# A change to a kernel

A Trainium2 kernel in Tile. Each change is traced through the code before it is run; then its result is given, and at the end why.

## The inputs

From the reference program:

~~~python
D_MODEL = 1024
BATCH = 1
SEQ = 2048
DEPTH = 1
DEC_BATCH = 1
DEC_SEQ = 64
PAST_LEN = 1024
CHUNK = 64
D_POOL = D_MODEL // 2
N_POOL_GROUPS = 4
POOL_GROUP = D_POOL // N_POOL_GROUPS
POOL_WINDOWS = (2, 4, 8, 16)
POOL_BUF = max(POOL_WINDOWS) - 1
D_LSTM = D_MODEL - D_POOL
N_HEADS = 4
HEAD_DIM = D_LSTM // N_HEADS
D_MIX = D_POOL + D_LSTM
D_IN = D_POOL + 4 * D_LSTM + 2 * N_HEADS
D_FF = 2816
CONV_W = 3
CONV_BUF = CONV_W - 1
EPS = 1e-6
kernel_name = 'hymba_pool_mlstm_convffn_stream'
_drawn_inputs = setup_inputs
def setup_inputs(seed: int = 0) -> dict:
    key = jax.random.key(seed)
    ks = jax.random.split(key, 32)
    f32 = jnp.float32
    nrm = lambda k, s, sc: jax.random.normal(k, s, f32) * sc
    b_i = nrm(ks[0], (DEPTH, N_HEADS), 0.1)
    b_f = jnp.linspace(3.0, 6.0, N_HEADS, dtype=f32)[None, :] + nrm(ks[1], (DEPTH, N_HEADS), 0.1)
    return {
        'x_prompt': nrm(ks[2], (BATCH, SEQ, D_MODEL), 1.0),
        'x_sample': nrm(ks[3], (DEC_BATCH, DEC_SEQ, D_MODEL), 1.0),
        'state_pool': nrm(ks[4], (DEPTH, DEC_BATCH, POOL_BUF, D_POOL), 1.0),
        'state_mlstm_C': nrm(ks[5], (DEPTH, DEC_BATCH, N_HEADS, HEAD_DIM, HEAD_DIM), 0.1),
        'state_mlstm_n': nrm(ks[6], (DEPTH, DEC_BATCH, N_HEADS, HEAD_DIM), 0.1),
        'state_mlstm_m': jax.random.uniform(ks[7], (DEPTH, DEC_BATCH, N_HEADS), f32, 0.0, 1.0),
        'state_conv': nrm(ks[8], (DEPTH, DEC_BATCH, CONV_BUF, 2 * D_FF), 1.0),
        'c_prompt': nrm(ks[9], (BATCH, D_MODEL), 1.0),
        'c_sample': nrm(ks[10], (DEC_BATCH, D_MODEL), 1.0),
        'w_ada': nrm(ks[11], (DEPTH, D_MODEL, 6 * D_MODEL), 0.5 * D_MODEL ** -0.5),
        'b_ada': nrm(ks[12], (DEPTH, 6 * D_MODEL), 0.01),
        'g_norm1': 1.0 + nrm(ks[13], (DEPTH, D_MODEL), 0.05),
        'w_in': nrm(ks[14], (DEPTH, D_MODEL, D_IN), D_MODEL ** -0.5),
        'b_gate': jnp.concatenate([b_i, b_f], -1),
        'w_pool': nrm(ks[15], (DEPTH, N_POOL_GROUPS, POOL_GROUP, POOL_GROUP), POOL_GROUP ** -0.5),
        's_pool': 1.0 + nrm(ks[16], (DEPTH, D_POOL), 0.05),
        'g_head': 1.0 + nrm(ks[17], (DEPTH, D_LSTM), 0.05),
        'w_out': nrm(ks[18], (DEPTH, D_MIX, D_MODEL), D_MIX ** -0.5),
        'g_norm2': 1.0 + nrm(ks[19], (DEPTH, D_MODEL), 0.05),
        'w_up': nrm(ks[20], (DEPTH, D_MODEL, 2 * D_FF), D_MODEL ** -0.5),
        'w_conv': nrm(ks[21], (DEPTH, CONV_W, 2 * D_FF), CONV_W ** -0.5),
        'b_conv': nrm(ks[22], (DEPTH, 2 * D_FF), 0.01),
        'w_down': nrm(ks[23], (DEPTH, D_FF, D_MODEL), D_FF ** -0.5),
        'g_final': 1.0 + nrm(ks[24], (D_MODEL,), 0.05),
    }
def setup_inputs(seed=0):
    import zlib
    import numpy as np
    out = dict(_drawn_inputs(seed))
    spreads = {}
    factors = {'state_pool': 3.271,
     'state_mlstm_m': 7.52,
     's_pool': 5.561,
     'g_head': 8.0,
     'b_conv': 34.177,
     'state_conv': 4.354}
    for name, (base, spread) in spreads.items():
        noise = np.random.default_rng([zlib.crc32(name.encode()), seed]).standard_normal(out[name].shape)
        drawn = base * np.exp(spread * noise) if base else spread * noise
        out[name] = __import__('jax').numpy.asarray(drawn.astype(out[name].dtype))
    for name, factor in factors.items():
        out[name] = (out[name] * factor).astype(out[name].dtype)
    return out
~~~

## The kernel

This version passes the check below. Parts that the changes do not touch are left out, as marked.

~~~python
from contextlib import ExitStack
import numpy as np
import concourse.bass as bass
import concourse.tile as tile
from concourse import mybir
from concourse._compat import with_exitstack
F32 = mybir.dt.float32
F32R = mybir.dt.float32r
AF = mybir.ActivationFunctionType
ALU = mybir.AluOpType
PSUM = bass.MemoryType.PSUM
DRAM = bass.MemoryType.DRAM
# ... lines 13 to 50 left out
def tile_layer(ctx: ExitStack, tc: tile.TileContext, xT, vecs, cst, rst, w_mod, w_ada, c_rows, w_qkou, w_v, w_pool,
# ... lines 52 to 54 left out
    cp = ctx.enter_context(tc.tile_pool(name="cp", bufs=1))
    wp = ctx.enter_context(tc.tile_pool(name="wp", bufs=WB))
    large, small, third = [ctx.enter_context(tc.tile_pool(name=nm, bufs=b, space=PSUM))
# ... lines 58 to 63 left out
    dr = ctx.enter_context(tc.tile_pool(name="dr", bufs=1, space=DRAM))
# ... lines 65 to 68 left out
    rctx, actx = ExitStack(), ExitStack()
    fctx = ctx.enter_context(ExitStack())
    sp = rctx.enter_context(tc.tile_pool(name="sp", bufs=5, side="right"))
    gap = rctx.enter_context(tc.tile_pool(name="gap", bufs=1, side="right"))
    gap = gap.tile([P, 56], F32, tag="gap", name="gap")
    mx = rctx.enter_context(tc.tile_pool(name="mx", bufs=KD, side="right"))
    hp = actx.enter_context(tc.tile_pool(name="hp", bufs=KD))
    sm = actx.enter_context(tc.tile_pool(name="sm", bufs=2))
# ... lines 77 to 99 left out
    live = [0]
# ... lines 101 to 103 left out
    x0, c0 = [[t[:, i * GT:(i + 1) * GT] for t in [big(mx.tile([P, 2, TMAX], F32R, tag="mx", name=f"mx{k}"))
                                                  for k in range(4)] for i in range(2)] for _ in range(2)]
# ... lines 106 to 130 left out
        return wp.tile([P, WN], F32, tag="raw", name="raw", bufs=RB)
# ... lines 132 to 182 left out
    for g in range(NG):
# ... lines 184 to 188 left out
        o.segs = [(0, GT, 0)] + ([(GT, TMAX, 1)] if o.last else [])
# ... lines 190 to 192 left out
        for bi, (lo, hi) in enumerate(o.blks):
            for (a, b, s) in o.segs:
# ... lines 195 to 249 left out
        held = None
# ... lines 251 to 287 left out
        u.at = pos[0]
# ... lines 289 to 368 left out
            if at == 4 and not quiet and not spare:
                tick(3)
            if spare and at in (1, 3, 4, 6):
                tick(1)
        for i in (1, 3):
            tick(i)
        for gen in list(bg[2]):
            if next(gen, 0) == 0:
                bg[2].remove(gen)
    def hl_tile(k):
        return hp.tile([P, 2, TMAX], F32R, tag="hl", name=f"hl{k}")
    def mx_tile(k):
        return mx.tile([P, 2, TMAX], F32R, tag="mx", name=f"mx{k}")
    def split(dst, src, w):
        act.activation(dst[:, 0, :w], src, AF.Copy)
        dve.tensor_tensor(out=dst[:, 1, :w], in0=src, in1=dst[:, 0, :w].bitcast(F32), op=ALU.subtract)
    def sq_acc(ssum, src, T, first):
        if first:
            act.activation(ssum[:, :T], src, AF.Square)
        else:
            s = scr()
            act.activation(s[:, :T], src, AF.Square)
            dve.tensor_tensor(out=ssum[:, :T], in0=ssum[:, :T], in1=s[:, :T], op=ALU.add)
    def ssum_tile():
        return sp.tile([P, TMAX], F32, tag="ssum", name="ssum", bufs=1)
    def rstd_cols(sums, o, out):
        ps = m2_ps()
        for ti, (lo, n, s) in enumerate(o.chunks):
            for i, t in enumerate(sums):
                pe.matmul(ps[:n, ti:ti + 1], t[:, lo:lo + n], ones[:, 0:1], start=(i == 0), stop=(i == len(sums) - 1))
        for (a, b, n, s) in o.tsegs:
            dve.tensor_scalar(out=out[:n, a:b], in0=ps[:n, a:b], scalar1=1.0 / D, scalar2=EPS,
                              op0=ALU.mult, op1=ALU.add)
            pool.tensor_tensor(out=out[:n, a:b], in0=out[:n, a:b], in1=half[:n, :b - a], op=ALU.pow)
    def rstd_rows(ssum, o, out, done):
        pt, R = m2_ps(), scr()
        for ti, (lo, n, s) in enumerate(o.chunks):
            c, d = ti % 4 * 32, ti // 4 * P
            pe.matmul(pt[c:c + 32, d:d + n], ones[:, 0:32], ssum[:, lo:lo + n], start=True, stop=True)
        dve.tensor_copy(R[:, :P], pt[:, :P])
        if o.last:
            dve.tensor_copy(R[:32, P:P + TS], pt[:32, P:P + TS])
        yield
        pt = m2_ps()
        pe.transpose(pt[:, :P], R[:, :P], ident)
        if o.last:
            pe.transpose(pt[:TS, P:P + 32], R[:32, P:P + TS], ident[:32, :32])
        pv = pt.rearrange("p (c t) -> p c t", t=32)
        for (a, b, n, s) in o.tsegs:
            dve.tensor_scalar(out=out[:n, a:b], in0=pv[:n, a:b, 0], scalar1=1.0 / D, scalar2=EPS,
                              op0=ALU.mult, op1=ALU.add)
            pool.tensor_tensor(out=out[:n, a:b], in0=out[:n, a:b], in1=half[:n, :b - a], op=ALU.pow)
        done.append(1)
    def bcast(rs, o, box):
        rb = sp.tile([P, TMAX], F32, tag="rb", name="rb", bufs=1)
        dg = scr()
        dh = sp.tile([P, TMAX], F32R, tag="scr", name="dh")
        dl = sp.tile([P, TMAX], F32R, tag="scr", name="dl")
        for (a, b, n, s) in o.tsegs:
            lo = a * P
            w = (b - a) * n
            v = dg[:n, lo:lo + w].rearrange("p (t c) -> p t c", c=n)
            dve.tensor_tensor(out=v, in0=ident[:n, :n].unsqueeze(1).broadcast_to([n, b - a, n]),
                              in1=rs[:n, a:b].unsqueeze(2).broadcast_to([n, b - a, n]), op=ALU.mult)
            act.activation(dh[:n, lo:lo + w], dg[:n, lo:lo + w], AF.Copy)
            dve.tensor_tensor(out=dl[:n, lo:lo + w], in0=dg[:n, lo:lo + w], in1=dh[:n, lo:lo + w].bitcast(F32),
                              op=ALU.subtract)
        yield
        yield
        for (a, b, n, s) in o.tsegs:
            lo = a * P
            w = (b - a) * n
            ps = m2_ps()
            pe.matmul(ps[:, :w], ones_r[:n, :], dh[:n, lo:lo + w], start=True, stop=False)
            pe.matmul(ps[:, :w], ones_r[:n, :], dl[:n, lo:lo + w], start=False, stop=True)
            act.activation(rb[:, lo:lo + w], ps[:, :w], AF.Copy)
        box.append(rb)
        yield
    def modulate(dst, x, k, rb, G, sh, o):
        t = scr()
        for (a, b, s) in o.segs:
            dve.scalar_tensor_tensor(out=t[:, a:b], in0=x[:, a:b], scalar=G[:, k, s:s + 1], in1=rb[:, a:b],
                                     op0=ALU.mult, op1=ALU.mult)
            act.activation(dst[:, 0, a:b], t[:, a:b], AF.Identity, bias=sh(k, s))
            dve.scalar_tensor_tensor(out=dst[:, 1, a:b], in0=t[:, a:b], scalar=sh(k, s),
                                     in1=dst[:, 0, a:b].bitcast(F32), op0=ALU.add, op1=ALU.subtract)
    x2d = dr.tile([KD, P, NTOK], F32, tag="x2d", name="x2d")
    h2d = dr.tile([KD, P, FT], F32, tag="h2d", name="h2d")
    Bd = dr.tile([len(BN), 4, P, 2, FH], F32, tag="Bd", name="Bd")
    RS2 = cp.tile([P, NCH], F32, tag="RS2", name="RS2")
    pool.memset(RS2, 0.0)
    RF = cp.tile([P, 6], F32, tag="RF", name="RF")
    pool.memset(RF, 0.0)
    def load_x(k, o):
        x = scr()
        nc.sync.dma_start(out=x[:, :o.T], in_=xT[k, :, o.t0:o.t0 + o.T])
        return x
    def norm_apply(o, box, h):
        xs = [big(hl_tile(k)) for k in range(KD)]
        for k, x in enumerate(xs):
            nc.sync.dma_start(out=x[:, :o.T], in_=xT[k, :, o.t0:o.t0 + o.T])
        yield
        for k, x in enumerate(xs):
            d = hl_tile(k)
            modulate(d, x, k, box[0], G1, sh1, o)
            h.append(d)
            if k != 3:
                yield
    def stat2(o, ssum):
        out = RS2[:, 4 * o.g:4 * o.g + len(o.chunks)]
        for _ in range(12):
            yield
        rstd_cols([ssum], o, out)
        yield
    def outproj(o, mix, between):
        order = [4, 5, 6, 7, 3, 2, 1, 0]
        ssum = None if o.last else ssum_tile()
        now = Urgent(nc.vector)
        nx = [load_x(n, o) for n in (0, 1)]
        for rows in [(0, 1)] + [(n,) for n in range(2, KD)]:
            xs = nx
            Ws = [Row() for _ in rows]
            pss = [[mm_ps() for _ in o.blks] for _ in rows]
            if len(rows) == 1:
                gemm(pss[0], Ws[0], mix, o, order=order, ups=(4,))
            else:
                for W, ps in zip(Ws, pss):
                    gemm(ps, W, mix, o, ks=order[:6], order=order)
                quiet.clear()
                for W, ps in zip(Ws, pss):
                    gemm(ps, W, mix, o, ks=order[6:], order=order, late=1)
            nx = [load_x(rows[-1] + 1, o)] if rows[-1] + 1 < KD else []
            for n, x, ps in zip(rows, xs, pss):
                for (bi, pa, pb, a, b, s) in o.pieces:
                    now.scalar_tensor_tensor(out=x[:, a:b], in0=ps[bi][:, pa:pb], scalar=gt1(n, s), in1=x[:, a:b],
                                             op0=ALU.mult, op1=ALU.add)
                nc.sync.dma_start(out=x2d[n, :, o.t0:o.t0 + o.T], in_=x[:, :o.T])
            if rows[0] == 0:
                between()
                if o.last:
                    ssum = fscr("ssum")
            for n, x in zip(rows, xs):
                sq_acc(ssum, x[:, :o.T], o.T, n == 0)
        if o.last:
            bg[0].append(stat2(o, ssum))
        else:
            side.append(rstd_rows(ssum, o, RS2[:, 4 * o.g:4 * o.g + len(o.chunks)], []))
    fgroups = []
    for g in range(NFG):
        o = Grp()
        o.g, o.t0, o.T = g, g * FT, FT
        o.last = g == NFG - 1
        o.segs = [(0, TP - o.t0, 0), (TP - o.t0, FT, 1)] if o.last else [(0, FT, 0)]
        o.pieces = [(i, max(a, i * FH) - i * FH, min(b, i * FH + FH) - i * FH, max(a, i * FH), min(b, i * FH + FH), s)
                    for i in range(2) for (a, b, s) in o.segs if max(a, i * FH) < min(b, i * FH + FH)]
        fgroups.append(o)
    B = []
    def fscr(dt=F32):
        if dt in ("rb", "ssum"):
            return spare[0].tile([P, FT], F32, tag=dt, name=dt)
        return spare[0].tile([P, FT], dt, tag="fscr", name="fscr", bufs=4)
    spare = []
    class Sums:
        def __init__(self):
            self.tiles = {}
        def make(self, nm, j):
# ... lines 535 to 619 left out
        after = dict(B11=[(b11, b12, b11)], B22=[(b12, b22, b12), (b22, b22, b11)], T1=[(b21, b21, b22)])
# ... lines 621 to 670 left out
    if True:
        a1 = actx.enter_context(tc.tile_pool(name="a1", bufs=1))
        a2 = actx.enter_context(tc.tile_pool(name="a2", bufs=2))
# ... lines 674 to 903 left out
        ET = mybir.EngineType
# ... lines 905 to 964 left out
        def gate_rows(o, gt, cols):
# ... lines 966 to 997 left out
            for (a, b, s) in o.segs:
# ... lines 999 to 1066 left out
        def lstm(o, hd, qko, va, cols, mix):
# ... lines 1068 to 1071 left out
            at = a2.tile([P, TMAX], F32, tag="at", name="at")
# ... lines 1073 to 1145 left out
            sf = sm.tile([P, 5], F32, tag="sf", name="sf")
            for (a, b, n, s) in o.tsegs:
                den = nd[:n, a:b, 128]
                dve.tensor_tensor(out=sf[:n, a:b], in0=den, in1=den, op=ALU.mult)
                dve.tensor_tensor(out=sf[:n, a:b], in0=sf[:n, a:b], in1=CL[:n, a:b, 2, hd], op=ALU.max)
                dve.scalar_tensor_tensor(out=sf[:n, a:b], in0=sf[:n, a:b], scalar=EPS, in1=sq[:n, a:b],
                                         op0=ALU.mult, op1=ALU.add)
                pool.tensor_tensor(out=sf[:n, a:b], in0=sf[:n, a:b], in1=half[:n, :b - a], op=ALU.pow)
                hs = nd[:n, a:b, 0:128]
                dve.tensor_tensor(out=hs, in0=hs, in1=sf[:n, a:b].unsqueeze(2).broadcast_to([n, b - a, P]),
                                  op=ALU.mult)
            def end():
                hp = scr()
                for (a, b, n, s) in o.tsegs:
                    lo, w = a * P, (b - a) * n
                    ph = m2_ps() if o.last else mm_ps()
                    for ti in range(a, b):
                        c0 = (ti - a) * n
                        pe.transpose(ph[:, c0:c0 + n], nd[:n, ti, 0:128], ident[:n, :n])
                    act.activation(hp[:, lo:lo + w], ph[:, :w], AF.Copy, scale=GH[:, hd:hd + 1])
                dve.scalar_tensor_tensor(out=hp[:, :T], in0=th[:, :T], scalar=1.0, in1=hp[:, :T],
                                         op0=ALU.add, op1=ALU.mult)
                split(mix, hp[:, :T], T)
            if hd < NH - 1:
                ends.append(end)
            else:
                for _ in range(5 - len(o.segs)):
                    yield
                end()
            yield
        def poolmix(o, gi, ps, mix):
            act, dve = Urgent(nc.scalar), Urgent(nc.vector)
            w = 2 << gi
            u = a1.tile([P, UE], F32, tag="u", name="u")
            s1 = a1.tile([P, UE], F32, tag="s1", name="s1")
            s2 = a1.tile([P, UE], F32, tag="s2", name="s2")
            E = UE if o.last else 16 + GT
            pool.tensor_copy(u[:, 0:16], UH[:, 0, gi, :])
            uo = (16, GT + 32)
            for (bi, pa, pb, a, b, s) in o.pieces:
                d0 = uo[s] + a - (GT if s else 0)
                act.activation(u[:, d0:d0 + b - a], ps[bi][:, pa:pb], AF.Copy)
            if o.last:
                pool.tensor_copy(u[:, 16 + GT:32 + GT], UH[:, 1, gi, :])
                pool.tensor_copy(PO[:, 0, gi, :], u[:, GT + 1:GT + 16])
                pool.tensor_copy(PO[:, 1, gi, :], u[:, UE - 15:UE])
            else:
                pool.tensor_copy(UH[:, 0, gi, :], u[:, GT:GT + 16])
            cur, sh, st = u, 1, 1
            bufs = [s1, s2]
            for i in range(gi + 1):
                nx = bufs[i % 2]
                dve.tensor_tensor(out=nx[:, st:E], in0=cur[:, st:E], in1=cur[:, st - sh:E - sh], op=ALU.add)
                cur = nx
                sh *= 2
                st += sh
            yield
            df = scr()
            for (a, b, s) in o.segs:
                d0 = uo[s]
                n = b - a
                if o.g == 0:
                    dve.tensor_tensor(out=df[:, 0:16], in0=cur[:, 16:32],
                                      in1=C[:, C_CNT + 16 * gi:C_CNT + 16 * gi + 16], op=ALU.mult)
                    dve.tensor_tensor(out=df[:, 0:16], in0=df[:, 0:16], in1=u[:, 16:32], op=ALU.subtract)
                    a, d0, n = 16, 32, n - 16
                dve.scalar_tensor_tensor(out=df[:, a:b], in0=cur[:, d0:d0 + n], scalar=1.0 / w, in1=u[:, d0:d0 + n],
                                         op0=ALU.mult, op1=ALU.subtract)
            split(mix, df[:, :o.T], o.T)
            yield
        def nothing():
            pass
        def leave():
            drain(1, 2, 3, 4)
            nc.sync.dma_start(out=o_pool, in_=PO)
            nc.sync.dma_start(out=o_C[:, 0], in_=SP[0])
            nc.sync.dma_start(out=o_C[:, 1], in_=SN)
            nc.sync.dma_start(out=o_m[0], in_=M[:, GT:GT + 1])
            nc.sync.dma_start(out=o_m[1], in_=M[:, TMAX + 1:TMAX + 2])
            actx.close()
# ... lines 1226 to 1231 stand in the diff
                bg[4].append(weight_sums())
            if o.g > 0:
                bg[3].append(ada(2 + o.g))
            if o.g == 0:
                with tc.manual_schedule(engines={ET.PE, ET.Activation, ET.DVE, ET.Pool}):
                    ps_v = first()
                    dve.tensor_copy(M[:, GT + 1:GT + 2], RV[:, 2:3])
                    dve.tensor_scalar(out=GH, in0=V[:, V_GH:V_GH + NH], scalar1=0.5, scalar2=None, op0=ALU.mult)
# ... lines 1240 to 1245 stand in the diff
            if o.g == 0:
                t = scr()
                nc.sync.dma_start(out=t[:P, :NH], in_=cst[:P, NCST + 512:NCST + 512 + NH])
                dve.tensor_copy(E_r, t[:P, :NH])
            if o.g == 0:
                bg[3].append(ada(2, quarter))
            if o.last:
                xs = [t[:, j * FH:(j + 1) * FH] for t in [big(mx_tile(k)) for k in range(4)] for j in range(3)]
            elif o.g:
                xs = rows_of(groups[o.g + 1])
            mix = [None] * NH + [mx_tile(NH + hd) for hd in range(NH)]
            box, hn = [], []
            q1 = None
            for hd in range(NH):
                qko = proj_qko(o, h, q1)
                q1 = proj_q(o, h) if o.g == 0 and hd == 0 else None
                if o.g == 0 and hd == 0:
                    xs = rows_of(groups[1])
                    t = scr()
                    tc.keep_in_program_order(nc.sync.dma_start(out=t[:, :512], in_=w_pool.rearrange("p g c -> p (g c)")))
                    for gi in range(4):
                        act.activation(WPT[:, gi * P:(gi + 1) * P], t[:, gi * P:(gi + 1) * P], AF.Copy,
                                       scale=V[:, V_SP + gi:V_SP + gi + 1])
                    side.append(fold())
                if o.g == 1 and hd == 0:
                    nc.sync.dma_start(out=SS, in_=st_C)
                    nc.sync.dma_start(out=UH[:, 1], in_=st_pool)
                if hd == 0:
                    drain(0)
                bg[0].append(lstm(o, hd, qko, va, cols, mix[4 + hd]))
                if hd == 0:
                    if o.last:
                        bg[1].append(norm_h(fgroups[0], xs, lambda dt: sp.tile([P, TMAX], dt, tag="scr", name="scr")))
                    else:
                        bg[1].append(norm1(groups[o.g + 1], xs, box))
            drain(3)
            while side:
                extra()
            quiet.append(1)
            mix[:NH] = [mx_tile(gi) for gi in range(NH)]
            for gi in U_ORDER:
                ps = proj(o, h)
                pg = poolmix(o, gi, ps, mix[gi])
                next(pg)
                bg[2].append(pg)
            drain(1)
            if o.last:
                outproj(o, mix, leave)
            else:
                bg[1].append(norm_apply(groups[o.g + 1], box, hn))
# ... lines 1296 to 1301 stand in the diff
    turn.update(mm=[third] * 2 + [large] * 4, m2=[small] * 2)
    PT = TP - fgroups[-1].t0
    EX = 2 + PT + 2 + TS
    UC = f1.tile([P, 2 * NF, 2], F32, tag="UC", name="UC")
    pool.memset(UC, 0.0)
    OC = f2.tile([P, 2, 2 * NF, 2], F32, tag="OC", name="OC")
    ahead[:] = [7, 4, WB, 1]
    live[0] = sum(u.w is not None for u in pend)
    todo = []
    def do(n=1):
        for _ in range(n):
            if todo:
                todo.pop(0)()
    def both_of(a, b):
        return lambda: (a(), b())
    def ext_tile(o, f, tag):
        ext = f1.tile([P, EX], F32, tag="e" + tag, name="e" + tag, bufs=EB)
        pool.tensor_copy(ext[:, 0:2], UC[:, f, :])
        if o.last:
            pool.tensor_copy(ext[:, PT + 2:PT + 4], V[:, V_SC + 2 * f:V_SC + 2 * f + 2])
        return ext
    def wc(j, f):
        return V[:, V_WC + 44 * j + f:V_WC + 44 * j + f + 1]
    def conv_scale(o, f, ext, tag):
        if o.last:
            pool.tensor_copy(OC[:, 0, f, :], ext[:, PT:PT + 2])
            pool.tensor_copy(OC[:, 1, f, :], ext[:, EX - 2:EX])
        else:
            pool.tensor_copy(UC[:, f, :], ext[:, FT:FT + 2])
        E = EX - 2 if o.last else FT
        t = f1.tile([P, EX], F32, tag="t", name="t" + tag, bufs=3)
        act.activation(t[:, :E], ext[:, 2:2 + E], AF.Identity, scale=wc(2, f), bias=V[:, V_BC + f:V_BC + f + 1])
        return t
    def conv_tap(o, f, ext, t, j):
        E = EX - 2 if o.last else FT
        dve.scalar_tensor_tensor(out=t[:, :E], in0=ext[:, j:j + E], scalar=wc(j, f), in1=t[:, :E],
                                 op0=ALU.mult, op1=ALU.add)
    def spans(o, half):
        return [(pa, pb, a + 2 + 2 * s) for (i, pa, pb, a, b, s) in o.pieces if i == half]
    later = []
    def behind():
        while later:
            later.pop(0)()
    def product(bk, Bo, nm, first):
        pump()
        settle()
        U = get_unit()
        if first:
            bk.start(FH)
        for kc in range(4):
            for pi, (a, b) in enumerate(PASSES):
                pe.matmul(bk.t[:, :FH], U[:, a, kc * P:(kc + 1) * P], Bo.at(nm, kc, b),
                          start=(first and kc == 0 and pi == 0), stop=(kc == 3 and pi == 2), skip_group_check=not first)
            if kc % 2:
                tick(0)
        live[0] -= 1
        behind()
    def plus(o, half, ext, u, bk):
        for (a, b, d) in spans(o, half):
            dve.tensor_tensor(out=ext[:, d:d + b - a], in0=bk.t[:, a:b], in1=u[:, a:b], op=ALU.add)
    def copied(o, half, ext, bk):
        for (a, b, d) in spans(o, half):
            act.activation(ext[:, d:d + b - a], bk.t[:, a:b], AF.Copy)
    class Bank:
        wide = 0
        def __init__(self):
            self.t = mm_ps()
        def start(self, w):
            self.wide = w
    free = []
    def take(seeded=False):
        while len(free) + len(used) < 6:
            free.append(Bank())
        i = next((i for i, bk in enumerate(free) if bk.wide >= FH), 0) if seeded else 0
        bk = free.pop(i)
        used.append(bk)
        if seeded and bk.wide < FH:
            pe.matmul(bk.t[:, :FH], ones_r, B[-1].at("B11", 0, 0), start=True, stop=True)
            bk.start(FH)
        return bk
# ... lines 1382 to 1424 left out
    class Pair:
# ... lines 1426 to 1503 left out
        def gate(self):
# ... lines 1505 to 1508 left out
            for (a, b, s) in self.o.segs:
# ... lines 1510 to 1567 left out
        def split_hi(self):
            self.d = f2.tile([P, 2, FT], F32R, tag="av", name="av", bufs=AVB)
            for (a, b, s) in self.o.segs:
                act.activation(self.d[:, 0, a:b], self.tg[:, a + 2 * s:b + 2 * s], AF.Copy)
            self.av[self.i] = self.d
        def split_lo(self):
            for (a, b, s) in self.o.segs:
# ... lines 1575 to 1599 left out
        tiles = [(t, min(P, FT - t)) for t in range(0, FT, P)]
# ... lines 1601 to 1620 left out
        tiles = [(t, min(P, hi - t)) for t in range(lo, hi, P)]
# ... lines 1622 to 1692 left out
    ET = mybir.EngineType
    fctx.enter_context(tc.manual_schedule(engines={ET.PE, ET.Activation, ET.DVE, ET.Pool}))
    def rows_add(o, n, lo, hi, bk):
        for (a, b, s) in o.segs:
# ... lines 1697 to 1790 left out
    for o in fgroups:
        Bo = B[o.g]
        held = None
        for pi, part in enumerate(PARTS[o.g]):
# ... lines 1795 to 1849 left out
            def down_end(n, bks, secs):
# ... lines 1851 to 1856 left out
                if ends and n == KD - 1:
                    sq7 = fscr()
                    for (a, b, s) in o.segs:
# ... lines 1860 to 1979 left out
~~~

## The check

Each version is built for the chip and then run in the instruction-level simulator with its race detector on. The run must end, and the outputs must be finite and agree with the reference within bounds. A version can fail by a data race, a semaphore race, a deadlock, NaN or inf, wrong values, a read of memory that it has not written, or a refusal by the build. The simulator fills memory that was never written with NaN and refuses most reads of bytes that still belong to an earlier tile. Tile gives a tile its slot at its first write; tiles of one tag take their slots in the order in which the code first writes them, while other ready work may be reordered; a deadlock over slots is found when the kernel is built. The race detector takes semaphore waits and drains, with what follows from them, as order. Queue order serves between TensorE's matmuls and transposes, except in the row-tile case below; on another engine it does not order a compute instruction's write after an earlier compute instruction's read, whatever the distance. It also counts as data races, when nothing orders them, two engines on one PSUM bank and 32-partition quadrant, reads included; two matmuls from different row tiles of one tiling mode into one bank and quadrant; and two Pool instructions in which different Q7 cores both read or both write the same 16 partitions, the cores being counted from each operand's start partition. A wait on an engine's compute instruction covers its earlier compute instructions. Most reads of SBUF or PSUM bytes last written under another tensor's name are refused, padding included.

## Change 1, to the kernel above

~~~diff
--- before.py
+++ after.py
@@ -1226,6 +1226,7 @@
             spare.append(fctx.enter_context(tc.tile_pool(name="f1", bufs=1)))
             B.append(Sums())
             bg[1].append(norm_sums(fgroups[0], B[0], fscr))
+        ctl = ExitStack()
         for o in groups:
             drain(1)
             if o.g == 1:
@@ -1240,6 +1241,7 @@
                     small_inputs()
                     cols = []
                     va = proj_v(o, h, cols)
+                ctl.enter_context(tc.manual_schedule(engines={ET.DVE, ET.Activation, ET.Pool}))
             else:
                 cols = []
                 va = proj_v(o, h, cols)
@@ -1296,6 +1298,7 @@
                 outproj(o, mix, nothing)
             h = hn
         drain(1, 2, 3, 4)
+        ctl.close()
         rctx.close()
     f1 = spare[0]
     f2 = fctx.enter_context(tc.tile_pool(name="f2", bufs=1, side="right"))
~~~

### Trace

1. The hunks, in order:
 - Hunk 1 creates `ctl = ExitStack()` before `for o in groups`. It touches no memory.
 - Hunk 2, in the `o.g == 0` branch, after that branch's own scheduled block, enters `tc.manual_schedule(engines={ET.DVE, ET.Activation, ET.Pool})` on `ctl`. No tile, tag, shape or operand changes. From here these three engines are issued in the order of the code, while PE and the DMA issuer stay free.
 - Hunk 3 closes `ctl` after the final `drain(1, 2, 3, 4)` and before `rctx.close()`.

2. Does the scope nest properly? The earlier block `with tc.manual_schedule(engines={ET.PE, ...})` holds the printed first half of the group-0 setup, and the new line is dedented out of it. `leave` closes `actx` and opens a pool on `fctx` while `ctl` is open, but these are separate stacks. The later `fctx` schedule is entered after `ctl.close()`. Nothing overlaps in the printed lines.

3. What can the new order break? Operands and data dependences are unchanged, so arithmetic stays the same. The hazard is over slots. An instruction that first writes a tile waits for the slot's old tile to be released. If the last read of that old tile stands later on an engine that is now in order, that engine is held behind the waiting write, and no other slot of the tag can come free, there is a cycle. Previously other ready work could overtake. The tags whose rings are full in code order need counting.

4. Pool `a1`, one slot each for `u`, `s1`, `s2`. `next(pg)` writes them, and the second half reads `u` and `cur` after the yield. The gemm tail runs `for gen in list(bg[2])` with `next(gen, 0)`, which advances the earlier generator. Whether each `proj` reaches that tail before the next `poolmix` depends on omitted lines, but the visible arrangement puts the reads first. No cycle is shown here.

5. Tag `hl`. The pool is `tc.tile_pool(name="hp", bufs=KD)`, and `hl_tile` passes no `bufs`. D_MODEL is 1024 and P is 128, so KD is 8 and there are 8 slots. In `norm_apply`, `xs = [big(hl_tile(k)) for k in range(KD)]` makes eight tiles, each first written by a `nc.sync.dma_start`. After the yield, `d = hl_tile(k)` makes a ninth for k = 0. First writes of one tag follow code order, so x0 to x7 take all eight slots before d0. The old `h` tiles must already be gone for that, so none of their slots is spare.

6. For an ordinary group, `o.segs = [(0, GT, 0)]`, a single trip. In `modulate`:
 - DVE: `t[:, a:b]` from `x[:, a:b]`, the only read of x0.
 - ACT: `dst[:, 0, a:b]`, the first write of d0.
 - DVE: `dst[:, 1, a:b]` from `t` and `dst[:, 0, a:b]`.

 After the first instruction x0 is finished and its slot goes to d0. In-order engines manage k = 0 to 7 this way, so this case closes.

7. For the last group, `[(GT, TMAX, 1)]` is appended, so `modulate` makes two trips on the same `x` and `dst`. Code order for k = 0 is:
 - V1: DVE reads x0[0:GT].
 - A1: ACT first writes d0, and needs a slot.
 - V2: DVE reads d0[:, 0, 0:GT], and needs A1.
 - V3: DVE reads x0[GT:TMAX].
 - A2 and V4 follow.

 x0 is not released before V3. Are x1 to x7 releasable sooner? Each is read only by its own `modulate`, later in DVE order than V3. So A1 waits for V3, V3 stands behind V2 on DVE, and V2 waits for A1. The cycle is closed.

8. Is that path inside the new scope? `bg[1].append(norm_apply(groups[o.g + 1], box, hn))` is reached in the group before the last, and the generator finishes at latest in `drain(1)` at the head of the last iteration. `ctl` was entered in group 0 and is closed after the loop, so it covers this. Before the change DVE could take V3 ahead of V2, since V3 needs only x0, `rb`, `G` and `t`, which explains how the same code could build.

9. Could `t` or `rb` free the cycle? `t` is one `scr` tile for both trips, already holding a slot from V1, and `rb` is shared. Neither supplies an `hl` slot. PE being free does not help, because no PE instruction reads x1 to x7 in this generator.

10. Other tags, `scr` with five slots, `ssum` with one and `mx` with eight among them, depend on omitted generators such as `norm1` and are left open. The `hl` cycle needs no unseen timing, since it follows from eight slots, code-order first writes and DVE order. The cycle rests on `manual_schedule` holding its named engines to code order. Forecast: a slot deadlock found while building, ahead of any simulated result.

Verdict before the run: it deadlocks (chance of passing: 5 in 100).

### Result

The version deadlocked.

~~~text
DeadlockException: Deadlock detected!
Tile hl0_5507 (needed by I-5510, InstActivation from kernel.py::452) is waiting for a slot of tag 'hl' of pool 'hp' (bufs=8); all of that tag's slots are held by hl0_5459, hl1_5460, hl2_5461, hl3_5462, hl4_5463, hl5_5464, hl6_5465, hl7_5466.
Tile raw_5682 (needed by I-5683, InstDMACopy from kernel.py::291) is waiting for a slot of tag 'raw' (without tag= or offset=, a tile's tag is its name) of pool 'wp' (bufs=5); all of that tag's slots are held by raw_5557, raw_5574, raw_5615, raw_5632, raw_5665.
Tile mx0_6228 (needed by I-6541, InstDMACopy from kernel.py::592) is waiting for a slot of tag 'mx' of pool 'mx' (bufs=8); all of that tag's slots are held by mx0_5151, mx1_5152, mx2_5153, mx3_5154, mx4_4387, mx5_4388, mx6_4389, mx7_4390.
If the tiles on a line above must be live at the same time, raise bufs= for their tag or give some of them another tag.
  line 1968, in kernel: with _tile.TileContext(nc) as tc:
~~~

## Trying a fix

Step 7 already found this fault. hl0_5507 is its d0, first written by the activation I-5510, and hl0_5459 to hl7_5466 are its x0 to x7, filling bufs=8. The repair tried here is to finish both DVE reads of x before any DVE instruction that needs dst.

~~~diff
--- before.py
+++ after.py
@@ -450,4 +450,5 @@
             dve.scalar_tensor_tensor(out=t[:, a:b], in0=x[:, a:b], scalar=G[:, k, s:s + 1], in1=rb[:, a:b],
                                      op0=ALU.mult, op1=ALU.mult)
+        for (a, b, s) in o.segs:
             act.activation(dst[:, 0, a:b], t[:, a:b], AF.Identity, bias=sh(k, s))
             dve.scalar_tensor_tensor(out=dst[:, 1, a:b], in0=t[:, a:b], scalar=sh(k, s),
~~~

With the loop split, DVE reads both segments of x0 into t, which releases its slot; only then does d0 need one. Operands and arithmetic stay the same, and no tile is added. The waits on raw_5682 and mx0_6228 are likely only consequences. The main risk is a second slot cycle that the first hid, over scr with five slots or in left-out generators with two segments. That risk is moderate. Chance of passing: 77 in 100.

The patched version passed the check.

The run confirms that splitting the loop cures the fault and that no second slot deadlock was hidden; the patched version was not run on a chip. The `raw` and `mx` waits ended with it. "only then does d0 need one" is false: the activation needs its slot once the first segment of `t` is written. The second read of x simply no longer stands behind it. `ctl` stays; the first segment's DVE write of `dst` now follows that read. The worry over left-out generators was a guess.

## Why change 1 failed

The rule that decides the case: under a schedule that holds DVE to code order, where no slot of the tag is spare, every DVE read of the old tile must precede the first DVE instruction that depends on the new tile's first write. That a slot is given at first write is stated in the check. That `manual_schedule` holds its engines to code order is inferred, and both runs agree with it. Before change 1 the second read of x could go ahead of the DVE write of `dst`, which protected these lines.

On a chip. The build stops while the instructions are being ordered, so no program exists and nothing reaches a chip.

The trace in hindsight. Steps 5 and 7 hold: eight x tiles fill the tag, and the two-segment loop closes the cycle.

The message bears out step 5's claim that no old slot was spare. It names neither step 8's group nor step 7's DVE pair, but the patched version, whose new order differs only where `o.segs` has two entries, bears them out. Step 4 rested partly on left-out lines. Step 10 left `scr`, `ssum` and `mx` open. `mx` appears as a further wait, as does `raw`, which no step counted; the patched version keeps `ctl` and passes, so none of these tags is a separate deadlock.

To carry over. When a change puts engines under `manual_schedule`, count the slots of each tag whose new tile reuses one of a source still to be read, and unroll inner loops over segments: where no slot is spare, every read of the old tile on a held engine should precede, in code order, the first instruction on the same engine that makes the new tile's first write or depends on it.
